# A change to a kernel

A Trainium2 kernel in Tile for eight cores. Each change is traced through the code before it is run; then its result is given, and at the end why.

## The inputs

From the reference program:

~~~python
D_MODEL = 2048
BATCH = 1
SEQ = 512
DEPTH = 1
D_MIX = D_MODEL
D_CONV = D_MIX // 2
CONV_WIDTH = 3
N_HEADS = 8
HEAD_DIM = 128
D_ATTN = N_HEADS * HEAD_DIM
N_KV_HEADS = 2
GQA_GROUP = N_HEADS // N_KV_HEADS
D_KV = N_KV_HEADS * HEAD_DIM
N_BRANCH = 3
CMP_LEN = 32
CMP_STRIDE = 16
CMP_HIDDEN = 256
SLC_LEN = 64
N_SLC = 16
WINDOW = 512
Q_BLOCK = 128
ROPE_THETA = 10000.0
D_FF = 4 * D_MODEL
EPS = 1e-6
FORCE_BONUS = 1e4
D_IN = 3 * D_CONV + D_ATTN + 2 * N_BRANCH * D_KV + N_BRANCH * N_HEADS
kernel_name = "hybrid_shortconv_nsa_adaln_block"
_drawn_inputs = setup_float32
def setup_float32(seed: int = 0) -> dict:
    key = jax.random.key(0)
    ks = jax.random.split(key, 24)
    f32 = jnp.float32
    def nrm(k, shape, s):
        return jax.random.normal(k, shape, f32) * s
    L = DEPTH
    return {
        "x": nrm(ks[0], (BATCH, SEQ, D_MODEL), 1.0),
        "c": nrm(ks[1], (BATCH, D_MODEL), 1.0),
        "w_ada": nrm(ks[2], (L, D_MODEL, 6 * D_MODEL), 0.5 * D_MODEL ** -0.5),
        "b_ada": nrm(ks[3], (L, 6 * D_MODEL), 0.02),
        "norm1_g": 1.0 + nrm(ks[4], (L, D_MODEL), 0.02),
        "w_in": nrm(ks[5], (L, D_MODEL, D_IN), D_MODEL ** -0.5),
        "conv_w": nrm(ks[6], (L, CONV_WIDTH, D_CONV), CONV_WIDTH ** -0.5),
        "conv_b": nrm(ks[7], (L, D_CONV), 0.02),
        "cmp_pe_k": nrm(ks[8], (L, CMP_LEN, HEAD_DIM), 0.1),
        "cmp_pe_v": nrm(ks[9], (L, CMP_LEN, HEAD_DIM), 0.1),
        "cmp_w1_k": nrm(ks[10], (L, CMP_LEN * HEAD_DIM, CMP_HIDDEN), (CMP_LEN * HEAD_DIM) ** -0.5),
        "cmp_w2_k": nrm(ks[11], (L, CMP_HIDDEN, HEAD_DIM), CMP_HIDDEN ** -0.5),
        "cmp_w1_v": nrm(ks[12], (L, CMP_LEN * HEAD_DIM, CMP_HIDDEN), (CMP_LEN * HEAD_DIM) ** -0.5),
        "cmp_w2_v": nrm(ks[13], (L, CMP_HIDDEN, HEAD_DIM), CMP_HIDDEN ** -0.5),
        "gnorm_conv_g": 1.0 + nrm(ks[14], (L, D_CONV), 0.02),
        "gnorm_attn_g": 1.0 + nrm(ks[15], (L, D_ATTN), 0.02),
        "w_out": nrm(ks[16], (L, D_MIX, D_MODEL), D_MIX ** -0.5),
        "norm2_g": 1.0 + nrm(ks[17], (L, D_MODEL), 0.02),
        "w_ff1": nrm(ks[18], (L, D_MODEL, D_FF), D_MODEL ** -0.5),
        "w_ff2": nrm(ks[19], (L, D_FF, D_MODEL), D_FF ** -0.5),
        "normf_g": 1.0 + nrm(ks[20], (D_MODEL,), 0.02),
    }
def setup_float32(seed=0):
    import zlib
    import numpy as np
    out = dict(_drawn_inputs(seed))
    spreads = {}
    factors = {'norm1_g': 7.133,
     'conv_b': 191.53,
     'cmp_pe_k': 8.0,
     'cmp_pe_v': 13.234,
     'gnorm_conv_g': 112.316,
     'gnorm_attn_g': 109.901,
     'norm2_g': 18.091,
     'normf_g': 24.011}
    for name, (base, spread) in spreads.items():
        noise = np.random.default_rng([zlib.crc32(name.encode()), seed]).standard_normal(out[name].shape)
        drawn = base * np.exp(spread * noise) if base else spread * noise
        out[name] = __import__('jax').numpy.asarray(drawn.astype(out[name].dtype))
    for name, factor in factors.items():
        out[name] = (out[name] * factor).astype(out[name].dtype)
    return out
def setup_inputs():
    return {k: jnp.asarray(v).astype(jnp.bfloat16) for k, v in setup_float32(0).items()}
~~~

## The kernel

This version passes the check below. Parts that the changes do not touch are left out, as marked.

~~~python
import numpy as np
import ml_dtypes
import concourse.bass as bass
from concourse import mybir
BF = mybir.dt.bfloat16
F32 = mybir.dt.float32
FP = mybir.dt.float16
ALU = mybir.AluOpType
ACT = mybir.ActivationFunctionType
AX = mybir.AxisListType
EPS = 1e-6
ALL = [list(range(8))]
EIGHT = ("core_a", "core_b", "hbm")
def input_shard_spec():
    return {
        "norm1_g": (None, EIGHT),
        "norm2_g": (None, EIGHT),
        "conv_w": (None, None, EIGHT),
        "conv_b": (None, EIGHT),
        "gnorm_conv_g": (None, EIGHT),
        "gnorm_attn_g": (None, EIGHT),
        "normf_g": (EIGHT,),
# ... lines 23 to 47 left out
def kernel(tc, ins, outs):
    nc = tc.nc
    V, S, G, P, SP = nc.vector, nc.scalar, nc.gpsimd, nc.tensor, nc.sync
    out = outs[0]
    ET = mybir.EngineType
# ... lines 53 to 62 left out
    pidV = V.partition_id()
    chain = []
    def wload(o, i, depth=3):
        ins_ = SP.dma_start(out=o, in_=i)
        if len(chain) >= depth:
            tc.add_manual_dep(
                ins_.ins,
                chain[-depth].ins.name,
                mybir.DependencyInfo(mybir.DependencyClass.Sync, mybir.DependencyReason.DATA),
                reason="dma depth",
            )
        chain.append(ins_)
        return ins_
    pending = []
    def fill(ns):
        t = 0
        while pending and t < ns:
            try:
                t += next(pending[0])
            except StopIteration:
                pending.pop(0)
    def drain(gen):
        if gen in pending:
            while pending[0] is not gen:
                fill(1)
            while pending and pending[0] is gen:
                fill(1)
# ... lines 90 to 93 left out
    ):
        def ps(tag, shape, dt=F32):
            n = {"mm": 2, "s": 3, "t": 2, "o": 1}[tag]
            return PS.tile(shape, dt, tag=tag, bufs=n, name="ps_" + tag)
        ident = K.tile([128, 128], BF, name="ident")
        idf = K.tile([128, 128], F32, name="idf")
        cc = K.tile([128, 2], F32, name="cc")
        mhalf = K.tile([128, 4], F32, name="mhalf")
        ones = K.tile([128, 1], BF, name="ones")
        wff1 = K.tile([128, 16, 1024], BF, name="wff1")
        vec = K.tile([128, 40], F32, name="vec")
        xo = K.tile([128, 4, 256], BF, name="xo")
        g12 = K.tile([128, 2, 256], BF, name="g12")
        nfB = K.tile([128, 256], F32, name="nfB")
        m2 = K.tile([128, 4], F32, name="m2")
        x1 = K.tile([128, 4, 256], F32, name="x1")
        e1 = K.tile([128, 8, 4], F32, name="e1")
        h2p = [K.tile([128, 259], BF, name=f"h2p{c}") for c in range(4)]
        x1b = [K.tile([128, 256], BF, name=f"x1b{c}") for c in range(4)]
        jk2 = K.tile([128, 256], BF, name="jk2")
        V.memset(mhalf[:], -0.5)
        V.memset(ones[:], 1.0)
        def rsq(o, ss, scale, tmp):
            V.tensor_scalar(out=tmp, in0=ss, scalar1=scale, scalar2=EPS, op0=ALU.mult, op1=ALU.add)
            G.tensor_tensor(out=o, in0=tmp, in1=mhalf[:, 0 : o.shape[-1]], op=ALU.pow)
        with tc.sbuf_pool(name="early", bufs=1) as E, tc.sbuf_pool(name="wk", bufs=2) as W:
            tab = E.tile([128, 1280], FP, name="tab")
            msk = E.tile([128, 640], BF, name="msk")
# ... lines 122 to 125 left out
            ycA = E.tile([128, 8, 516], BF, name="ycA")
            yaA = [E.tile([128, 8, 129], BF, name=f"yaA{c}") for c in range(4)]
            wgA = E.tile([128, 8, 48], BF, name="wgA")
            kvA = E.tile([128, 8, 512], FP, name="kvA")
            hidA = E.tile([128, 8, 62], F32, name="hidA")
# ... lines 131 to 138 left out
            def ag(o, i, pat="R p f -> S p R f", a2a=False):
                s = sem.pop(0)
                kw = dict(rearrange=pat) if a2a else dict(repeat=pat)
                inc = cc1.remote_dma_broadcast_einops(o, i, remote_sem=s, **kw)
                cc1.wait_inc(s, inc, acquire=[o])
            crow = E.tile([16, 128], BF, name="crow")
            rows1 = E.tile([14, 128], BF, name="rows1")
            rows2 = E.tile([26, 128], BF, name="rows2")
            ada1 = E.tile([128, 16, 2, 256], BF, tag="b16", bufs=2, name="ada")
            x = E.tile([128, 4, 2048], BF, tag="b16", bufs=2, name="x")
# ... lines 149 to 153 left out
            for h in range(2):
                S.dma_start(out=rows1[6 * h : 6 * h + 6, :], in_=bsrc[h, bass.ds(pidA, 1), :, :])
            def xload(c):
                wload(x[:, c, :], ins["x"][0, c * 128 : (c + 1) * 128, :])
            xload(0)
            pidS = SP.partition_id()
            def ada_load(t, js):
                for kh in range(2):
                    for n, j in enumerate(js):
                        wload(
                            t[:, 8 * kh : 8 * kh + 8, n, :],
                            asrc[:, 8 * kh : 8 * kh + 8, j, bass.ds(pidS * 256, 256)],
                        )
            ada_load(ada1, [0, 1])
            for c in (1, 2, 3):
                xload(c)
            wsrc = ins["w_in"][0, :, :].rearrange("(k p) n -> p k n", p=128)
            wkv = E.tile([128, 16, 256], BF, tag="w8", bufs=2, name="wkv")
# ... lines 172 to 176 left out
            wgp = E.tile([128, 2, 24], BF, name="wgp")
# ... lines 178 to 181 left out
            wqc = [E.tile([128, 16, 128], BF, tag="wqc", bufs=4, name=f"wqc{n}") for n in range(4)]
# ... lines 183 to 185 left out
            def either(out_, k_, v_):
                a_ = SP.dma_start(out=out_, in_=k_, cond=isk)
                b_ = SP.dma_start(out=out_, in_=v_, cond=isv)
                tc.declare_no_dep(b_.ins, a_.ins, reason="only one of the two runs")
            either(rows2[8:24, :], ins["cmp_pe_k"][0, :, :], ins["cmp_pe_v"][0, :, :])
            cw1 = E.tile([128, 16, 256], BF, tag="w8", bufs=2, name="cw1")
# ... lines 192 to 199 left out
            for n, off in ((1, 1024), (2, 2048)):
                for kh in range(2):
# ... lines 202 to 204 left out
                    )
            SP.dma_start(out=msk[:], in_=d_msk[:, 0:640])
            cw2 = E.tile([128, 2, 2, 128], BF, name="cw2")
            for n, nm in enumerate(("cmp_w2_k", "cmp_w2_v")):
                SP.dma_start(out=cw2[:, n, :, :], in_=ins[nm][0, :, :].rearrange("(t p) n -> p t n", p=128))
# ... lines 210 to 213 left out
            ada2 = E.tile([128, 16, 2, 256], BF, tag="b16", bufs=2, name="ada2")
            ada_load(ada2, [2, 5])
            wout = E.tile([128, 16, 256], BF, tag="w8", bufs=2, name="wout")
# ... lines 217 to 219 left out
            ada3 = E.tile([128, 16, 2, 256], BF, tag="b16", bufs=2, name="ada3")
# ... lines 221 to 231 left out
            cT = E.tile([128, 16], F32, name="cT")
            V.tensor_copy(cT[:], pc[:])
            th = E.tile([128, 16], F32, name="th")
            S.activation(th[:], cT[:], ACT.Tanh, scale=0.5)
            V.tensor_scalar(out=th[:], in0=th[:], scalar1=0.5, scalar2=0.5, op0=ALU.mult, op1=ALU.add)
            sc = E.tile([128, 16], FP, name="sc")
# ... lines 238 to 242 left out
            def b_of(j):
                return vec[:, j : j + 7 : 6]
            def gemv(t, pg):
                for kt in range(16):
                    for n in range(2):
                        for h in range(2):
                            P.matmul(
                                pg[:, 2 * n + h : 2 * n + h + 1],
                                lhsT=t[:, kt, n, h * 128 : (h + 1) * 128], rhs=sc[:, kt : kt + 1],
                                start=(kt == 0 and n == 0 and h == 0), stop=(kt == 15 and n == 1 and h == 1),
                            )
                            yield 33
            hT = K.tile([128, 16, 512], FP, tag="hT", name="hT")
            rr = [W.tile([128, 1], F32, bufs=4, name="r") for _ in range(4)]
            xs = {}
            def xsq(c):
                sa = W.tile([128, 1], F32, name="sa")
                sb = W.tile([128, 1], F32, name="sb")
                jk = E.tile([128, 2, 1024], BF, tag="jkz", name="jk")
                S.activation(jk[:, 0, :], x[:, c, 0:1024], ACT.Square, accum_out=sa[:])
                V.scalar_tensor_tensor(
                    out=jk[:, 1, :], in0=x[:, c, 1024:2048], scalar=1.0, in1=x[:, c, 1024:2048],
                    op0=ALU.mult, op1=ALU.mult, accum_out=sb[:],
                )
                tmp = W.tile([128, 1], F32, name="tmp")
                V.tensor_scalar(out=tmp[:], in0=sb[:], scalar1=sa[:], scalar2=None, op0=ALU.add)
                rsq(rr[c][:], tmp[:], 1.0 / 2048, tmp[:])
            def xdg(c):
                dg = W.tile([128, 128], FP, name="dg")
                V.tensor_scalar(out=dg[:], in0=ident[:], scalar1=rr[c][:], scalar2=None, op0=ALU.mult)
                return dg
            def xtrans(c, dg):
                for kq in range(4):
                    pt = ps("mm" if kq % 2 else "s", [128, 4, 128])
                    for k in range(4):
                        kt = 4 * kq + k
                        P.matmul(
                            pt[:, k, :], lhsT=x[:, c, kt * 128 : (kt + 1) * 128], rhs=dg[:],
                            start=True, stop=True,
                        )
                    dst = hT[:, 4 * kq : 4 * kq + 4, c * 128 : (c + 1) * 128]
                    if kq % 2 == 0:
                        S.copy(dst, pt[:])
                    else:
                        V.tensor_copy(dst, pt[:])
            xsq(0)
            xtrans(0, xdg(0))
            pg = ps("t", [128, 4])
            for _ in gemv(ada1, pg):
                pass
            e1p = E.tile([128, 4], F32, name="e1p")
            t1 = E.tile([128, 2], F32, name="t1")
            V.tensor_tensor(out=e1p[:, 2:4], in0=pg[:, 0:2], in1=b_of(0), op=ALU.add)
            V.tensor_tensor(out=t1[:], in0=pg[:, 2:4], in1=b_of(1), op=ALU.add)
            V.scalar_tensor_tensor(
                out=e1p[:, 0:2], in0=t1[:], scalar=1.0, in1=vec[:, 12:14], op0=ALU.add, op1=ALU.mult
            )
            ag(e1[:], e1p[:])
            S.dma_start(out=rows2[0:2, :], in_=ins["norm2_g"][0, :].rearrange("(k p) -> k p", p=128))
            S.dma_start(out=rows2[2:5, :], in_=ins["conv_w"][0, :, :])
            xsq(1)
            xsq(2)
            xtrans(1, xdg(1))
            xsq(3)
            xtrans(2, xdg(2))
            xtrans(3, xdg(3))
# ... lines 309 to 325 left out
            ckv = E.tile([128, 512], FP, tag="c1", name="ckv")
            skv = E.tile([128, 512], FP, tag="c2", name="skv")
# ... lines 328 to 330 left out
            def projg(w, pm):
                for kt in range(16):
                    P.matmul(pm[:], lhsT=w(kt), rhs=hT[:, kt, :], start=(kt == 0), stop=(kt == 15))
                    yield 263
            def steps(g, n=1000):
                for _ in range(n):
                    if next(g, None) is None:
                        return
            def rope1(pm, scale):
                u = W.tile([128, 512], FP, name="u")
                S.activation(u[:], pm[:], ACT.Copy, scale=scale)
                return u
            def rope2(u, co, si, dst):
                pr = ps("t", [128, 512])
                P.matmul(pr[:], lhsT=rotM, rhs=u[:], start=True, stop=True)
                a = W.tile([128, 512], FP, bufs=1, name="ra")
                b = W.tile([128, 512], FP, bufs=1, name="rb")
                V.tensor_tensor(out=a[:], in0=u[:], in1=co, op=ALU.mult)
                V.tensor_tensor(out=b[:], in0=pr[:], in1=si, op=ALU.mult)
                return V.tensor_tensor(out=dst, in0=a[:], in1=b[:], op=ALU.add)
            kvS = E.tile([128, 8, 512], FP, name="kvS")
# ... lines 352 to 362 left out
            pmq = ps("mm", [128, 512])
            gq = projg(lambda kt: wqc[0][:, kt, :], pmq)
            steps(gq, 5)
            kvdone = rope2(u1_, ckv[:], skv[:], kvS[:, 4, :])
            V.tensor_copy(kvS[:, 5:7, :], kvS[:, 4:5, :].to_broadcast([128, 2, 512]))
            S.copy(kvS[:, 7, :], kvS[:, 4, :])
            ag(kvA[:], kvS[:], "R p S f -> S p R f", a2a=True)
            tc.add_manual_dep(
                wb_[0].ins, kvdone.ins.name,
                mybir.DependencyInfo(mybir.DependencyClass.Sync, mybir.DependencyReason.DATA),
                reason="exchange first",
            )
            steps(gq)
            uq = rope1(pmq, 128.0 ** -0.5)
            pv2 = ps("t", [128, 26], BF)
            P.transpose(pv2[:], rows2[:], ident[0:26, 0:26])
            V.tensor_copy(vec[:, 14:40], pv2[:])
            kvc = E.tile([128, 3, 512], FP, name="kvc")
            V.memset(kvc[:, 2, :], 0.0)
            for g in range(2):
                V.tensor_copy(kvc[:, g, 0:496], kvS[:, 4 * g, bass.ds((pidV % 2) * 16, 496)])
            V.tensor_copy(kvc[:, 2, 0:16], vec[:, 22:38])
            wg = E.tile([128, 16, 3], BF, name="wg")
            V.tensor_copy(wg[:], wgA[:].rearrange("p r (h n) -> p (r h) n", h=2)[:, :, bass.ds(pidV * 3, 3)])
            hidS = E.tile([128, 8, 62], F32, name="hidS")
            qT = E.tile([128, 512], FP, name="qT")
            phs = []
            for t in range(2):
# ... lines 391 to 398 left out
                pec = E.tile([128, 1], F32, name=f"pec{t}")
# ... lines 400 to 415 left out
            gate = E.tile([128, 4, 3], F32, name="gate")
            S.activation(gate[:], pgt[:], ACT.Tanh, scale=0.5)
            V.tensor_scalar(out=gate[:], in0=gate[:], scalar1=0.5, scalar2=0.5, op0=ALU.mult, op1=ALU.add)
            vm = E.tile([128, 1], F32, name="vm")
            V.tensor_scalar(out=vm[:], in0=cmpb[:, 0, 0:1], scalar1=0.0, scalar2=None, op0=ALU.is_ge)
            V.tensor_tensor(out=gate[:, 0, 0:1], in0=gate[:, 0, 0:1], in1=vm[:], op=ALU.mult)
            ycp = E.tile([128, 516], BF, name="ycp")
            def conv():
                pm = ps("mm", [128, 512])
                yield from projg(lambda kt: wqc[1][:, kt, :], pm)
                ucs = E.tile([128, 512], BF, tag="c1", name="ucs")
# ... lines 427 to 429 left out
                vpad = E.tile([128, 514], BF, tag="c2", name="vpad")
                V.memset(vpad[:, 0:2], 0.0)
                V.tensor_tensor(out=vpad[:, 2:514], in0=pm[:], in1=ucs[:], op=ALU.mult)
                z = E.tile([128, 512], F32, tag="jkz", name="z")
                V.tensor_scalar(
                    out=z[:], in0=vpad[:, 2:514], scalar1=vec[:, 18:19], scalar2=vec[:, 19:20],
                    op0=ALU.mult, op1=ALU.add,
                )
# ... lines 438 to 447 left out
                ysq = E.tile([128, 512], BF, tag="c1", name="ysq")
# ... lines 449 to 451 left out
            def conv_end():
                yield from ()
                pq = ps("t", [128, 4])
                for c in range(4):
                    P.matmul(
                        pq[:, c : c + 1], lhsT=conv.ysq[:, c * 128 : (c + 1) * 128], rhs=ones[:],
                        start=True, stop=True,
                    )
                V.tensor_copy(ycp[:, 512:516], pq[:])
                ag(ycA[:], ycp[:])
            def mod_g():
                pg = ps("t", [128, 4])
                yield from gemv(ada2, pg)
                gcol = E.tile([128, 6], FP, name="gcol")
# ... lines 466 to 485 left out
            def mod_n2():
                pg = ps("t", [128, 4])
                yield from gemv(ada3, pg)
                V.tensor_tensor(out=m2[:, 2:4], in0=pg[:, 0:2], in1=b_of(3), op=ALU.add)
                t2 = E.tile([128, 2], F32, name="t2")
                V.tensor_tensor(out=t2[:], in0=pg[:, 2:4], in1=b_of(4), op=ALU.add)
                V.scalar_tensor_tensor(
                    out=m2[:, 0:2], in0=t2[:], scalar=1.0, in1=vec[:, 14:16], op0=ALU.add, op1=ALU.mult
                )
            g_conv, g_cend, g_mg, g_n2 = conv(), conv_end(), mod_g(), mod_n2()
            pending += [g_conv]
            kcT = E.tile([128, 128], FP, name="kcT")
            vcm = E.tile([128, 128], FP, name="vcm")
            Gt = E.tile([128, 2, 2, 128], FP, name="Gt")
            def gelu():
                hx = E.tile([128, 2, 62], F32, name="hx")
                ha = E.tile([128, 2, 62], F32, name="ha")
                hb = E.tile([128, 2, 62], F32, name="hb")
                V.tensor_tensor(out=hx[:], in0=hidA[:, 0:4:2, :], in1=hidA[:, 1:4:2, :], op=ALU.add)
                V.tensor_tensor(out=ha[:], in0=hx[:], in1=hx[:], op=ALU.mult)
                V.tensor_scalar(out=ha[:], in0=ha[:], scalar1=0.044715, scalar2=1.0, op0=ALU.mult, op1=ALU.add)
                V.tensor_tensor(out=ha[:], in0=ha[:], in1=hx[:], op=ALU.mult)
                S.activation(hb[:], ha[:], ACT.Tanh, scale=0.7978845608028654)
                V.tensor_scalar(out=hb[:], in0=hb[:], scalar1=0.5, scalar2=0.5, op0=ALU.mult, op1=ALU.add)
                V.memset(Gt[:], 0.0)
                V.tensor_tensor(
                    out=Gt[:, :, :, 0:31], in0=hb[:].rearrange("p k (t j) -> p k t j", t=2),
                    in1=hx[:].rearrange("p k (t j) -> p k t j", t=2), op=ALU.mult,
                )
            def cmp2():
                pk = ps("t", [128, 2, 128])
                for t in range(2):
                    P.matmul(pk[:, 0, :], lhsT=cw2[:, 0, t, :], rhs=Gt[:, 0, t, :], start=(t == 0), stop=(t == 1))
                for t in range(2):
                    P.matmul(pk[:, 1, :], lhsT=Gt[:, 1, t, :], rhs=cw2[:, 1, t, :], start=(t == 0), stop=(t == 1))
                V.tensor_copy(kcT[:], pk[:, 0, :])
                S.copy(vcm[:], pk[:, 1, :])
            kT = {1: kvA[:, 4, :], 2: kvA[:, 6, :]}
            vN = {}
            for b, sl in ((1, 5), (2, 7)):
                vN[b] = E.tile([128, 4, 128], FP, name=f"vN{b}")
            def vtrans():
                for b, sl in ((1, 5), (2, 7)):
                    pt = ps("t", [128, 4, 128], FP)
                    for kb in range(4):
                        P.transpose(pt[:, kb, :], kvA[:, sl, kb * 128 : (kb + 1) * 128], identF)
                    S.copy(vN[b][:], pt[:])
            st = [dict() for _ in range(4)]
            ptc = E.tile([128, 4, 128], BF, name="ptc")
            def a_s(c):
                n = (c + 1) * 128
                d = st[c]
                qc = qT[:, c * 128 : (c + 1) * 128]
                d["nm"] = W.tile([128, 2], F32, name="nm")
                d["rs"] = W.tile([128, 2], F32, name="rs")
                d["p"] = {}
                for b in (1, 2):
                    sp = ps("s", [128, n])
                    if n > 128:
                        P.matmul(sp[:, 0 : n - 128], lhsT=qc, rhs=kT[b][:, 0 : n - 128], start=True, stop=True)
                    P.matmul(sp[:, n - 128 : n], lhsT=qc, rhs=kT[b][:, n - 128 : n], start=True, stop=False)
                    P.matmul(sp[:, n - 128 : n], lhsT=ident[:], rhs=causal, start=False, stop=True)
                    V.tensor_reduce(out=d["nm"][:, b - 1 : b], in_=sp[:], axis=AX.X, op=ALU.max, negate=True)
                    pb = W.tile([128, n], BF, tag=f"pb{b}", name=f"pb{b}")
                    S.activation(
                        pb[:], sp[:], ACT.Exp, bias=d["nm"][:, b - 1 : b], accum_out=d["rs"][:, b - 1 : b]
                    )
                    d["p"][b] = pb
            def a_d(c):
                d = st[c]
                V.reciprocal(d["rs"][:], d["rs"][:])
                V.tensor_tensor(out=d["rs"][:], in0=d["rs"][:], in1=gate[:, c, 1:3], op=ALU.mult)
                d["dg"] = {}
                for b in (1, 2):
                    dg = W.tile([128, 128], BF, tag="dgw", bufs=4, name="dgw")
                    G.tensor_scalar(
                        out=dg[:], in0=ident[:], scalar1=d["rs"][:, b - 1 : b], scalar2=None, op0=ALU.mult
                    )
                    d["dg"][b] = dg
            def a_t(c):
                d = st[c]
                d["pt"] = {}
                for b in (1, 2):
                    pt = ps("t", [128, (c + 1) * 128])
                    for kb in range(c + 1):
                        P.matmul(
                            pt[:, kb * 128 : (kb + 1) * 128], lhsT=d["p"][b][:, kb * 128 : (kb + 1) * 128],
                            rhs=d["dg"][b][:], start=True, stop=True,
                        )
                    pts = E.tile([128, (c + 1) * 128], BF, name=f"pts{c}{b}")
                    if b == 1:
                        V.tensor_copy(pts[:], pt[:])
                    else:
                        S.copy(pts[:], pt[:])
                    d["pt"][b] = pts
            cm = {}
            def x_s():
                sp = ps("s", [128, 4, 128])
                for c in range(4):
                    P.matmul(
                        sp[:, c, :], lhsT=qT[:, c * 128 : (c + 1) * 128], rhs=kcT[:], start=True, stop=False
                    )
                    P.matmul(sp[:, c, :], lhsT=ident[:], rhs=cmpb[:, c, :], start=False, stop=True)
                nm = E.tile([128, 4], F32, name="nmc")
                rs = E.tile([128, 4], F32, name="rsc")
                V.tensor_reduce(out=nm[:], in_=sp[:], axis=AX.X, op=ALU.max, negate=True)
                pc_ = E.tile([128, 4, 128], BF, name="pcmp")
                for c in range(4):
                    S.activation(
                        pc_[:, c, :], sp[:, c, :], ACT.Exp, bias=nm[:, c : c + 1], accum_out=rs[:, c : c + 1]
                    )
                cm["p"], cm["rs"] = pc_, rs
            def x_d():
                rs = cm["rs"]
                V.reciprocal(rs[:], rs[:])
                V.tensor_tensor(out=rs[:], in0=rs[:], in1=gate[:, :, 0], op=ALU.mult)
                cm["dg"] = []
                for c in range(4):
                    dg = W.tile([128, 128], BF, tag="dgc", bufs=4, name="dgc")
                    G.tensor_scalar(out=dg[:], in0=ident[:], scalar1=rs[:, c : c + 1], scalar2=None, op0=ALU.mult)
                    cm["dg"].append(dg)
            def x_t():
                pt = ps("t", [128, 4, 128])
                for c in range(4):
                    P.matmul(pt[:, c, :], lhsT=cm["p"][:, c, :], rhs=cm["dg"][c][:], start=True, stop=True)
                S.copy(ptc[:], pt[:])
            def a_o(c):
                d = st[c]
                po = ps("o", [128, 128])
                P.matmul(po[:], lhsT=vcm[:], rhs=ptc[:, c, :], start=True, stop=False)
                for b in (1, 2):
                    for kb in range(c + 1):
                        P.matmul(
                            po[:], lhsT=vN[b][:, kb, :], rhs=d["pt"][b][:, kb * 128 : (kb + 1) * 128],
                            start=False, stop=(b == 2 and kb == c),
                        )
                d["yap"] = W.tile([128, 129], BF, name="yap")
                d["sq"] = W.tile([128, 128], BF, name="sq")
                S.activation(d["sq"][:], po[:], ACT.Square)
                V.tensor_scalar(
                    out=d["yap"][:, 0:128], in0=po[:], scalar1=vec[:, 21:22], scalar2=None, op0=ALU.mult
                )
            def a_q(c):
                d = st[c]
                pq = ps("o", [128, 1])
                P.matmul(pq[:], lhsT=d["sq"][:], rhs=ones[:], start=True, stop=True)
                V.tensor_copy(d["yap"][:, 128:129], pq[:])
                ag(yaA[c][:], d["yap"][:])
            fill(1500)
            vtrans()
            a_s(0)
            fill(1000)
            a_s(1)
            gelu()
            a_d(0)
            fill(1000)
            cmp2()
            a_t(0)
            fill(700)
            a_s(2)
            a_d(1)
            x_s()
            fill(1200)
            a_t(1)
            fill(800)
            a_d(2)
            a_s(3)
            x_d()
            fill(800)
            a_t(2)
            fill(800)
            x_t()
            a_d(3)
            fill(700)
            a_o(0)
            a_t(3)
            a_q(0)
            a_o(1)
            fill(500)
            a_q(1)
            a_o(2)
            drain(g_conv)
            pending += [g_mg]
            a_q(2)
            a_o(3)
            fill(900)
            steps(g_cend)
            a_q(3)
            drain(g_mg)
            ctx1.__exit__(None, None, None)
            h2T = K.tile([128, 4, 8, 259], BF, tag="hT", name="h2T")
# ... lines 677 to 679 left out
            rc = E.tile([128, 4], F32, name="rc")
            sc4 = E.tile([128, 4], F32, name="sc4")
            tc4 = E.tile([128, 4], F32, name="tc4")
            def o_c(c):
                pw = ps("mm" if c < 2 else "s", [128, 2, 256])
                for R in range(8):
                    P.matmul(
                        pw[:, 0, :], lhsT=ycA[:, R, c * 128 : (c + 1) * 128], rhs=wout[:, R, :],
                        start=(R == 0), stop=(R == 7),
                    )
                u1 = W.tile([128, 256], F32, name="u1")
                st[c]["u1"] = u1
                st[c]["pw"] = pw
            def o_a(c):
                d = st[c]
                pw, u1 = d["pw"], d["u1"]
                for R in range(8):
                    P.matmul(
                        pw[:, 1, :], lhsT=yaA[c][:, R, 0:128], rhs=wout[:, 8 + R, :],
                        start=(R == 0), stop=(R == 7),
                    )
                V.scalar_tensor_tensor(
                    out=u1[:], in0=pw[:, 0, :], scalar=rc[:, c : c + 1], in1=xo[:, c, :], op0=ALU.mult, op1=ALU.add
                )
                V.scalar_tensor_tensor(
                    out=x1b[c][:], in0=pw[:, 1, :], scalar=ra[:, c : c + 1], in1=u1[:], op0=ALU.mult, op1=ALU.add
                )
                with nc.allow_low_precision(reason="partial sum of squares travels as bf16"):
                    S.activation(jk2[:], x1b[c][:], ACT.Square, accum_out=h2p[c][:, 258:259])
                S.copy(h2p[c][:, 128:258:129], m2[:, 2:4])
            def o_x(c):
                d = st[c]
                V.scalar_tensor_tensor(
                    out=x1[:, c, :], in0=d["pw"][:, 1, :], scalar=ra[:, c : c + 1], in1=d["u1"][:],
                    op0=ALU.mult, op1=ALU.add,
                )
            def o_t(c):
                px = ps("t", [128, 2, 128], BF)
                for h in range(2):
                    P.transpose(px[:, h, :], x1b[c][:, h * 128 : (h + 1) * 128], ident[:])
                V.tensor_scalar(
                    out=h2p[c][:, 0:128], in0=px[:, 0, :], scalar1=m2[:, 0:1], scalar2=None, op0=ALU.mult,
                )
                S.activation(h2p[c][:, 129:257], px[:, 1, :], ACT.Copy, scale=m2[:, 1:2])
                ag(h2T[:, c, :, :], h2p[c][:])
            ra = E.tile([128, 4], F32, name="ra1")
            sa4 = E.tile([128, 4], F32, name="sa4")
            ta4 = E.tile([128, 4], F32, name="ta4")
# ... lines 728 to 731 left out
            def ra_of(c):
                V.tensor_reduce(
                    out=sa4[:, c : c + 1], in_=yaA[c][:, :, 128:129].rearrange("p r c -> p c r"),
                    axis=AX.X, op=ALU.add,
                )
                rsq(ra[:, c : c + 1], sa4[:, c : c + 1], 1.0 / 1024, ta4[:, c : c + 1])
# ... lines 738 to 740 left out
            steps(g_n2)
            o_a(0)
            o_c(1)
            o_t(0)
            o_x(0)
            o_a(1)
            o_c(2)
            o_t(1)
            o_x(1)
# ... lines 750 to 752 left out
            o_x(2)
            o_a(3)
# ... lines 755 to 757 left out
        with tc.sbuf_pool(name="late", bufs=1) as L, tc.sbuf_pool(name="wk2", bufs=2) as W:
            wff2 = L.tile([128, 64, 256], BF, name="wff2")
# ... lines 760 to 762 left out
            aT = [L.tile([128, 8, 8, 256], BF, name=f"aT{h}") for h in range(2)]
            fA = [L.tile([128, 8, 257], BF, name=f"fA{c}") for c in range(4)]
            r2B = L.tile([128, 4, 128], F32, name="r2B")
            shw = L.tile([128, 8], F32, name="shw")
            with tc.collective(
                replica_groups=ALL, shared_outs=[t[:] for t in aT] + [t[:] for t in fA], sems=12
            ) as cc1:
                sem = list(cc1.sems)
                def ag2(o, i, pat):
                    s = sem.pop(0)
                    inc = cc1.remote_dma_broadcast_einops(o, i, remote_sem=s, repeat=pat)
                    cc1.wait_inc(s, inc, acquire=[o])
                def r2_of(hf):
                    s2 = W.tile([128, 2], F32, name="s2")
                    r2 = W.tile([128, 2], F32, name="r2")
                    V.tensor_reduce(
                        out=s2[:], in_=h2T[:, 2 * hf : 2 * hf + 2, :, 258], axis=AX.X, op=ALU.add
                    )
                    rsq(r2[:], s2[:], 1.0 / 2048, s2[:])
                    return r2
                def r2_bc(hf, r2):
                    pr = ps("t", [128, 2, 128])
                    for c in range(2):
                        P.matmul(
                            pr[:, c, :], lhsT=r2[:, c : c + 1].to_broadcast([128, 128]), rhs=idf[:],
                            start=True, stop=True,
                        )
                    S.copy(r2B[:, 2 * hf : 2 * hf + 2, :], pr[:])
                def f1(hf, m):
                    w = 129 if hf == 0 else 128
                    pf = ps("mm", [128, 2, w])
                    for kt in range(16):
                        R, h = kt // 2, kt % 2
                        P.matmul(
                            pf[:], lhsT=wff1[:, kt, m * 128 : (m + 1) * 128],
                            rhs=h2T[:, 2 * hf : 2 * hf + 2, R, 129 * h : 129 * h + w],
                            start=(kt == 0), stop=(kt == 15),
                        )
                    return pf
                def f1e(hf, m, pf, dst):
                    if hf == 0:
                        V.tensor_copy(shw[:, m : m + 1], pf[:, 0, 128:129])
                    t = W.tile([128, 2, 128], F32, name="t")
                    V.tensor_tensor(
                        out=t[:], in0=pf[:, :, 0:128], in1=r2B[:, 2 * hf : 2 * hf + 2, :], op=ALU.mult
                    )
                    rl = W.tile([128, 256], F32, name="rl")
                    S.activation(rl[:], t[:].rearrange("p a b -> p (a b)"), ACT.Relu, bias=shw[:, m : m + 1])
                    V.tensor_tensor(out=dst, in0=rl[:], in1=rl[:], op=ALU.mult)
                fold = iter(range(16))
                def fold2():
                    q = next(fold, None)
                    if q is not None:
                        V.tensor_tensor(
                            out=wff2[:, 4 * q : 4 * q + 4, :], in0=wff2[:, 4 * q : 4 * q + 4, :],
                            in1=g12[:, 1:2, :].to_broadcast([128, 4, 256]), op=ALU.mult,
                        )
                for hf in range(2):
                    r2 = r2_of(hf)
                    for mp in range(4):
                        ap_ = W.tile([128, 2, 256], BF, tag="ap", bufs=3, name="ap")
                        for m in range(2):
                            pf = f1(hf, 2 * mp + m)
                            if mp == 0 and m == 0:
                                r2_bc(hf, r2)
# ... lines 828 to 835 left out
                for c in range(4):
# ... lines 837 to 844 left out
                    tt = W.tile([128, 256], F32, name="tt")
                    V.tensor_tensor(out=tt[:], in0=pf[:], in1=x1[:, c, :], op=ALU.add)
                    fp = W.tile([128, 257], BF, name="fp")
                    jk3 = W.tile([128, 256], BF, name="jk3")
# ... lines 849 to 852 left out
                    sf = W.tile([128, 1], F32, name="sf")
                    rf = W.tile([128, 1], F32, name="rf")
# ... lines 855 to 859 left out
                    for q in range(2):
                        fo = W.tile([128, 4, 256], BF, bufs=4, name="fo")
# ... lines 862 to 870 left out
~~~

## The check

Each version is built for the chip and then run in the instruction-level simulator with its race detector on. The run must end, and the outputs must be finite and agree with the reference within bounds. A version can fail by a data race, a semaphore race, a deadlock, NaN or inf, wrong values, a read of memory that it has not written, or a refusal by the build. The simulator fills memory that was never written with NaN and refuses most reads of bytes that still belong to an earlier tile. Tile gives a tile its slot at its first write; tiles of one tag take their slots in the order in which the code first writes them, while other ready work may be reordered; a deadlock over slots is found when the kernel is built.

## Change 1, to the kernel above

~~~diff
--- before.py
+++ after.py
@@ -156,6 +156,7 @@
             def xload(c):
                 wload(x[:, c, :], ins["x"][0, c * 128 : (c + 1) * 128, :])
             xload(0)
+            xload(1)
             pidS = SP.partition_id()
             def ada_load(t, js):
                 for kh in range(2):
@@ -165,7 +166,7 @@
                             asrc[:, 8 * kh : 8 * kh + 8, j, bass.ds(pidS * 256, 256)],
                         )
             ada_load(ada1, [0, 1])
-            for c in (1, 2, 3):
+            for c in (2, 3):
                 xload(c)
             wsrc = ins["w_in"][0, :, :].rearrange("(k p) n -> p k n", p=128)
             wkv = E.tile([128, 16, 256], BF, tag="w8", bufs=2, name="wkv")
@@ -204,13 +205,13 @@
                         wsrc[:, 8 * kh : 8 * kh + 8, bass.ds(off + pidS * 128, 128)],
                     )
             SP.dma_start(out=msk[:], in_=d_msk[:, 0:640])
-            cw2 = E.tile([128, 2, 2, 128], BF, name="cw2")
-            for n, nm in enumerate(("cmp_w2_k", "cmp_w2_v")):
-                SP.dma_start(out=cw2[:, n, :, :], in_=ins[nm][0, :, :].rearrange("(t p) n -> p t n", p=128))
             wb_ = [
                 wload(wqc[3][:, 8 * kh : 8 * kh + 8, :], wsrc[:, 8 * kh : 8 * kh + 8, bass.ds(pidS * 128, 128)])
                 for kh in range(2)
             ]
+            cw2 = E.tile([128, 2, 2, 128], BF, name="cw2")
+            for n, nm in enumerate(("cmp_w2_k", "cmp_w2_v")):
+                SP.dma_start(out=cw2[:, n, :, :], in_=ins[nm][0, :, :].rearrange("(t p) n -> p t n", p=128))
             ada2 = E.tile([128, 16, 2, 256], BF, tag="b16", bufs=2, name="ada2")
             ada_load(ada2, [2, 5])
             wout = E.tile([128, 16, 256], BF, tag="w8", bufs=2, name="wout")
@@ -254,14 +255,13 @@
                             yield 33
             hT = K.tile([128, 16, 512], FP, tag="hT", name="hT")
             rr = [W.tile([128, 1], F32, bufs=4, name="r") for _ in range(4)]
-            xs = {}
-            def xsq(c):
+            jk = E.tile([128, 2048], BF, tag="jkz", name="jk")
+            def xsq(c, na=1088):
                 sa = W.tile([128, 1], F32, name="sa")
                 sb = W.tile([128, 1], F32, name="sb")
-                jk = E.tile([128, 2, 1024], BF, tag="jkz", name="jk")
-                S.activation(jk[:, 0, :], x[:, c, 0:1024], ACT.Square, accum_out=sa[:])
+                S.activation(jk[:, 0:na], x[:, c, 0:na], ACT.Square, accum_out=sa[:])
                 V.scalar_tensor_tensor(
-                    out=jk[:, 1, :], in0=x[:, c, 1024:2048], scalar=1.0, in1=x[:, c, 1024:2048],
+                    out=jk[:, na:2048], in0=x[:, c, na:2048], scalar=1.0, in1=x[:, c, na:2048],
                     op0=ALU.mult, op1=ALU.mult, accum_out=sb[:],
                 )
                 tmp = W.tile([128, 1], F32, name="tmp")
@@ -286,23 +286,23 @@
                     else:
                         V.tensor_copy(dst, pt[:])
             xsq(0)
+            pg = ps("t", [128, 4])
+            e1p = E.tile([128, 4], F32, name="e1p")
+            t1 = E.tile([128, 2], F32, name="t1")
             xtrans(0, xdg(0))
-            pg = ps("t", [128, 4])
+            xsq(1)
+            S.dma_start(out=rows2[0:2, :], in_=ins["norm2_g"][0, :].rearrange("(k p) -> k p", p=128))
+            S.dma_start(out=rows2[2:5, :], in_=ins["conv_w"][0, :, :])
+            xtrans(1, xdg(1))
             for _ in gemv(ada1, pg):
                 pass
-            e1p = E.tile([128, 4], F32, name="e1p")
-            t1 = E.tile([128, 2], F32, name="t1")
             V.tensor_tensor(out=e1p[:, 2:4], in0=pg[:, 0:2], in1=b_of(0), op=ALU.add)
             V.tensor_tensor(out=t1[:], in0=pg[:, 2:4], in1=b_of(1), op=ALU.add)
             V.scalar_tensor_tensor(
                 out=e1p[:, 0:2], in0=t1[:], scalar=1.0, in1=vec[:, 12:14], op0=ALU.add, op1=ALU.mult
             )
             ag(e1[:], e1p[:])
-            S.dma_start(out=rows2[0:2, :], in_=ins["norm2_g"][0, :].rearrange("(k p) -> k p", p=128))
-            S.dma_start(out=rows2[2:5, :], in_=ins["conv_w"][0, :, :])
-            xsq(1)
             xsq(2)
-            xtrans(1, xdg(1))
             xsq(3)
             xtrans(2, xdg(2))
             xtrans(3, xdg(3))
@@ -362,25 +362,27 @@
             u1_ = rope1(pm1, 1.0)
             pmq = ps("mm", [128, 512])
             gq = projg(lambda kt: wqc[0][:, kt, :], pmq)
-            steps(gq, 5)
-            kvdone = rope2(u1_, ckv[:], skv[:], kvS[:, 4, :])
+            steps(gq, 2)
+            rope2(u1_, ckv[:], skv[:], kvS[:, 4, :])
             V.tensor_copy(kvS[:, 5:7, :], kvS[:, 4:5, :].to_broadcast([128, 2, 512]))
             S.copy(kvS[:, 7, :], kvS[:, 4, :])
             ag(kvA[:], kvS[:], "R p S f -> S p R f", a2a=True)
+            steps(gq)
+            uq = rope1(pmq, 128.0 ** -0.5)
+            Gt = E.tile([128, 2, 2, 128], FP, name="Gt")
+            G.memset(Gt[:], 0.0)
+            kvc = E.tile([128, 3, 512], FP, name="kvc")
+            V.memset(kvc[:, 2, :], 0.0)
+            for g in range(2):
+                kvdone = V.tensor_copy(kvc[:, g, 0:496], kvS[:, 4 * g, bass.ds((pidV % 2) * 16, 496)])
             tc.add_manual_dep(
                 wb_[0].ins, kvdone.ins.name,
                 mybir.DependencyInfo(mybir.DependencyClass.Sync, mybir.DependencyReason.DATA),
                 reason="exchange first",
             )
-            steps(gq)
-            uq = rope1(pmq, 128.0 ** -0.5)
             pv2 = ps("t", [128, 26], BF)
             P.transpose(pv2[:], rows2[:], ident[0:26, 0:26])
             V.tensor_copy(vec[:, 14:40], pv2[:])
-            kvc = E.tile([128, 3, 512], FP, name="kvc")
-            V.memset(kvc[:, 2, :], 0.0)
-            for g in range(2):
-                V.tensor_copy(kvc[:, g, 0:496], kvS[:, 4 * g, bass.ds((pidV % 2) * 16, 496)])
             V.tensor_copy(kvc[:, 2, 0:16], vec[:, 22:38])
             wg = E.tile([128, 16, 3], BF, name="wg")
             V.tensor_copy(wg[:], wgA[:].rearrange("p r (h n) -> p (r h) n", h=2)[:, :, bass.ds(pidV * 3, 3)])
@@ -431,10 +433,7 @@
                 V.memset(vpad[:, 0:2], 0.0)
                 V.tensor_tensor(out=vpad[:, 2:514], in0=pm[:], in1=ucs[:], op=ALU.mult)
                 z = E.tile([128, 512], F32, tag="jkz", name="z")
-                V.tensor_scalar(
-                    out=z[:], in0=vpad[:, 2:514], scalar1=vec[:, 18:19], scalar2=vec[:, 19:20],
-                    op0=ALU.mult, op1=ALU.add,
-                )
+                S.activation(z[:], vpad[:, 2:514], ACT.Identity, bias=vec[:, 19:20], scale=vec[:, 18:19])
                 yield 0
                 for k in (1, 0):
                     V.scalar_tensor_tensor(
@@ -496,21 +495,20 @@
             pending += [g_conv]
             kcT = E.tile([128, 128], FP, name="kcT")
             vcm = E.tile([128, 128], FP, name="vcm")
-            Gt = E.tile([128, 2, 2, 128], FP, name="Gt")
             def gelu():
                 hx = E.tile([128, 2, 62], F32, name="hx")
                 ha = E.tile([128, 2, 62], F32, name="ha")
-                hb = E.tile([128, 2, 62], F32, name="hb")
                 V.tensor_tensor(out=hx[:], in0=hidA[:, 0:4:2, :], in1=hidA[:, 1:4:2, :], op=ALU.add)
                 V.tensor_tensor(out=ha[:], in0=hx[:], in1=hx[:], op=ALU.mult)
-                V.tensor_scalar(out=ha[:], in0=ha[:], scalar1=0.044715, scalar2=1.0, op0=ALU.mult, op1=ALU.add)
-                V.tensor_tensor(out=ha[:], in0=ha[:], in1=hx[:], op=ALU.mult)
-                S.activation(hb[:], ha[:], ACT.Tanh, scale=0.7978845608028654)
-                V.tensor_scalar(out=hb[:], in0=hb[:], scalar1=0.5, scalar2=0.5, op0=ALU.mult, op1=ALU.add)
-                V.memset(Gt[:], 0.0)
-                V.tensor_tensor(
-                    out=Gt[:, :, :, 0:31], in0=hb[:].rearrange("p k (t j) -> p k t j", t=2),
-                    in1=hx[:].rearrange("p k (t j) -> p k t j", t=2), op=ALU.mult,
+                V.scalar_tensor_tensor(
+                    out=ha[:], in0=ha[:], scalar=1.0 / 0.044715, in1=hx[:], op0=ALU.add, op1=ALU.mult
+                )
+                S.activation(ha[:], ha[:], ACT.Tanh, scale=0.7978845608028654 * 0.044715)
+                return hx, ha
+            def gelu2(hx, ha):
+                V.scalar_tensor_tensor(
+                    out=Gt[:, :, :, 0:31], in0=ha[:].rearrange("p k (t j) -> p k t j", t=2), scalar=1.0,
+                    in1=hx[:].rearrange("p k (t j) -> p k t j", t=2), op0=ALU.add, op1=ALU.mult,
                 )
             def cmp2():
                 pk = ps("t", [128, 2, 128])
@@ -518,8 +516,8 @@
                     P.matmul(pk[:, 0, :], lhsT=cw2[:, 0, t, :], rhs=Gt[:, 0, t, :], start=(t == 0), stop=(t == 1))
                 for t in range(2):
                     P.matmul(pk[:, 1, :], lhsT=Gt[:, 1, t, :], rhs=cw2[:, 1, t, :], start=(t == 0), stop=(t == 1))
-                V.tensor_copy(kcT[:], pk[:, 0, :])
-                S.copy(vcm[:], pk[:, 1, :])
+                S.activation(kcT[:], pk[:, 0, :], ACT.Copy, scale=0.5)
+                S.activation(vcm[:], pk[:, 1, :], ACT.Copy, scale=0.5)
             kT = {1: kvA[:, 4, :], 2: kvA[:, 6, :]}
             vN = {}
             for b, sl in ((1, 5), (2, 7)):
@@ -558,7 +556,7 @@
                 d["dg"] = {}
                 for b in (1, 2):
                     dg = W.tile([128, 128], BF, tag="dgw", bufs=4, name="dgw")
-                    G.tensor_scalar(
+                    V.tensor_scalar(
                         out=dg[:], in0=ident[:], scalar1=d["rs"][:, b - 1 : b], scalar2=None, op0=ALU.mult
                     )
                     d["dg"][b] = dg
@@ -602,7 +600,7 @@
                 cm["dg"] = []
                 for c in range(4):
                     dg = W.tile([128, 128], BF, tag="dgc", bufs=4, name="dgc")
-                    G.tensor_scalar(out=dg[:], in0=ident[:], scalar1=rs[:, c : c + 1], scalar2=None, op0=ALU.mult)
+                    V.tensor_scalar(out=dg[:], in0=ident[:], scalar1=rs[:, c : c + 1], scalar2=None, op0=ALU.mult)
                     cm["dg"].append(dg)
             def x_t():
                 pt = ps("t", [128, 4, 128])
@@ -622,54 +620,53 @@
                 d["yap"] = W.tile([128, 129], BF, name="yap")
                 d["sq"] = W.tile([128, 128], BF, name="sq")
                 S.activation(d["sq"][:], po[:], ACT.Square)
-                V.tensor_scalar(
-                    out=d["yap"][:, 0:128], in0=po[:], scalar1=vec[:, 21:22], scalar2=None, op0=ALU.mult
-                )
+                S.activation(d["yap"][:, 0:128], po[:], ACT.Copy, scale=vec[:, 21:22])
             def a_q(c):
                 d = st[c]
                 pq = ps("o", [128, 1])
                 P.matmul(pq[:], lhsT=d["sq"][:], rhs=ones[:], start=True, stop=True)
                 V.tensor_copy(d["yap"][:, 128:129], pq[:])
                 ag(yaA[c][:], d["yap"][:])
-            fill(1500)
+            pending += [g_cend, g_mg]
+            fill(500)
             vtrans()
             a_s(0)
-            fill(1000)
+            fill(900)
             a_s(1)
-            gelu()
             a_d(0)
-            fill(1000)
+            fill(600)
+            a_t(0)
+            ge = gelu()
+            fill(900)
+            a_d(1)
+            gelu2(*ge)
+            a_s(2)
+            fill(500)
             cmp2()
-            a_t(0)
-            fill(700)
-            a_s(2)
-            a_d(1)
+            a_t(1)
+            fill(900)
             x_s()
-            fill(1200)
-            a_t(1)
-            fill(800)
             a_d(2)
             a_s(3)
+            fill(900)
+            a_t(2)
             x_d()
-            fill(800)
-            a_t(2)
-            fill(800)
+            fill(900)
+            a_d(3)
             x_t()
-            a_d(3)
+            fill(500)
+            a_t(3)
+            a_o(0)
+            fill(500)
+            a_o(1)
+            a_q(0)
+            fill(500)
+            a_o(2)
+            a_q(1)
+            fill(500)
+            a_o(3)
+            a_q(2)
             fill(700)
-            a_o(0)
-            a_t(3)
-            a_q(0)
-            a_o(1)
-            fill(500)
-            a_q(1)
-            a_o(2)
-            drain(g_conv)
-            pending += [g_mg]
-            a_q(2)
-            a_o(3)
-            fill(900)
-            steps(g_cend)
             a_q(3)
             drain(g_mg)
             ctx1.__exit__(None, None, None)
@@ -680,6 +677,14 @@
             rc = E.tile([128, 4], F32, name="rc")
             sc4 = E.tile([128, 4], F32, name="sc4")
             tc4 = E.tile([128, 4], F32, name="tc4")
+            def r2_of(hf):
+                s2 = K.tile([128, 2], F32, name=f"s2{hf}")
+                r2 = K.tile([128, 2], F32, name=f"r2{hf}")
+                V.tensor_reduce(
+                    out=s2[:], in_=h2T[:, 2 * hf : 2 * hf + 2, :, 258], axis=AX.X, op=ALU.add
+                )
+                rsq(r2[:], s2[:], 1.0 / 2048, s2[:])
+                return r2
             def o_c(c):
                 pw = ps("mm" if c < 2 else "s", [128, 2, 256])
                 for R in range(8):
@@ -687,7 +692,10 @@
                         pw[:, 0, :], lhsT=ycA[:, R, c * 128 : (c + 1) * 128], rhs=wout[:, R, :],
                         start=(R == 0), stop=(R == 7),
                     )
-                u1 = W.tile([128, 256], F32, name="u1")
+                u1 = x1[:, c, :]
+                V.scalar_tensor_tensor(
+                    out=u1, in0=pw[:, 0, :], scalar=rc[:, c : c + 1], in1=xo[:, c, :], op0=ALU.mult, op1=ALU.add
+                )
                 st[c]["u1"] = u1
                 st[c]["pw"] = pw
             def o_a(c):
@@ -699,10 +707,7 @@
                         start=(R == 0), stop=(R == 7),
                     )
                 V.scalar_tensor_tensor(
-                    out=u1[:], in0=pw[:, 0, :], scalar=rc[:, c : c + 1], in1=xo[:, c, :], op0=ALU.mult, op1=ALU.add
-                )
-                V.scalar_tensor_tensor(
-                    out=x1b[c][:], in0=pw[:, 1, :], scalar=ra[:, c : c + 1], in1=u1[:], op0=ALU.mult, op1=ALU.add
+                    out=x1b[c][:], in0=pw[:, 1, :], scalar=ra[:, c : c + 1], in1=u1, op0=ALU.mult, op1=ALU.add
                 )
                 with nc.allow_low_precision(reason="partial sum of squares travels as bf16"):
                     S.activation(jk2[:], x1b[c][:], ACT.Square, accum_out=h2p[c][:, 258:259])
@@ -710,7 +715,7 @@
             def o_x(c):
                 d = st[c]
                 V.scalar_tensor_tensor(
-                    out=x1[:, c, :], in0=d["pw"][:, 1, :], scalar=ra[:, c : c + 1], in1=d["u1"][:],
+                    out=x1[:, c, :], in0=d["pw"][:, 1, :], scalar=ra[:, c : c + 1], in1=d["u1"],
                     op0=ALU.mult, op1=ALU.add,
                 )
             def o_t(c):
@@ -738,20 +743,21 @@
             for c in range(4):
                 ra_of(c)
             o_c(0)
+            o_c(1)
             steps(g_n2)
             o_a(0)
-            o_c(1)
+            o_a(1)
             o_t(0)
-            o_x(0)
-            o_a(1)
             o_c(2)
             o_t(1)
+            o_x(0)
             o_x(1)
             o_a(2)
             o_c(3)
             o_t(2)
+            o_a(3)
             o_x(2)
-            o_a(3)
+            r2a = r2_of(0)
             o_t(3)
             o_x(3)
             ctx2.__exit__(None, None, None)
@@ -772,14 +778,6 @@
                     s = sem.pop(0)
                     inc = cc1.remote_dma_broadcast_einops(o, i, remote_sem=s, repeat=pat)
                     cc1.wait_inc(s, inc, acquire=[o])
-                def r2_of(hf):
-                    s2 = W.tile([128, 2], F32, name="s2")
-                    r2 = W.tile([128, 2], F32, name="r2")
-                    V.tensor_reduce(
-                        out=s2[:], in_=h2T[:, 2 * hf : 2 * hf + 2, :, 258], axis=AX.X, op=ALU.add
-                    )
-                    rsq(r2[:], s2[:], 1.0 / 2048, s2[:])
-                    return r2
                 def r2_bc(hf, r2):
                     pr = ps("t", [128, 2, 128])
                     for c in range(2):
@@ -818,13 +816,16 @@
                             in1=g12[:, 1:2, :].to_broadcast([128, 4, 256]), op=ALU.mult,
                         )
                 for hf in range(2):
-                    r2 = r2_of(hf)
                     for mp in range(4):
                         ap_ = W.tile([128, 2, 256], BF, tag="ap", bufs=3, name="ap")
+                        if hf == 0 and mp == 1:
+                            r2b = r2_of(1)
                         for m in range(2):
                             pf = f1(hf, 2 * mp + m)
-                            if mp == 0 and m == 0:
-                                r2_bc(hf, r2)
+                            if hf == 0 and mp == 0 and m == 0:
+                                r2_bc(0, r2a)
+                            if hf == 0 and mp == 3 and m == 0:
+                                r2_bc(1, r2b)
                             f1e(hf, 2 * mp + m, pf, ap_[:, m, :])
                             if hf == 1:
                                 fold2()
~~~

### Trace

1. The hunks, in order.
   - x loads: `xload(1)` moves ahead of `ada_load(ada1, [0, 1])` (`x`, `ada1`, tag b16).
   - `cw2` loads move behind `wb_` on SP.
   - `jk` becomes one tile (tag jkz), split at 1088; `xs = {}` is removed.
   - `pg` is declared earlier (PSUM tag t), and xsq(1), xtrans(1) and two `rows2` DMAs precede the gemv.
   - `kvdone` becomes the second `kvc` copy, behind `steps(gq)`; `Gt` is zeroed earlier, on G.
   - `z` is made by ScalarE Identity.
   - `gelu` is split and refolded, with 0.5 moved into `kcT` and `vcm`.
   - `dgw` and `dgc` move from G to V; `yap` moves to S.
   - g_cend and g_mg join `pending`, and the attention calls are reordered.
   - `u1` becomes `x1[:, c, :]`, written in `o_c`; the o_* calls are reordered.
   - `r2_of` moves out, with K tiles s20, r20, s21, r21; `r2_bc` moves.

2. Tag b16. `xload(0)` still makes the first write of `x`, then `ada1`. `ada2` and `ada3` wait for those two tiles, whose printed readers are xsq/xtrans and gemv(ada1). None of these needs a later load, so slot reuse cannot cycle. The chain is only three deep and always points backwards.

3. The SP wait. `wb_[0]` waits for `kvdone`, which is now later in the code. Could `kvdone` need something behind `wb_` on SP, such as `cw2`, `ada2`, `wout` or `ada3`? The copy reads `kvS[:, 4 * g, ...]`: slot 4 comes from rope2, and slot 0 is made in a left-out part before it. Ahead of it are `steps(gq)`, which reads `wqc[0]`, and V memset of `kvc[:, 2, :]`. The `rows2` transpose and its `vec` copy stand after `kvdone`. `cw2` is read only in `cmp2`. The dependency therefore runs one way, as far as printed lines show.

4. xsq. S writes `jk[:, 0:1088]` and V writes `jk[:, 1088:2048]`: 2176 and 1920 bytes, 4096 in all, as 2 x 1024 bf16 was. The two reads of `x` cover 0..2047 once, so sa + sb is the same sum. All four trips share one tile, and each engine's rewrite falls on its own part. `z` (2048 bytes, same tag) is first written in conv, after the last xsq. No visible line reads `xs`.

5. `pg`. Its first write is the first gemv matmul, after xtrans(1), which uses tags mm and s. Only the first gemv matmul has `start`; the bank belongs to `pg` alone, so no other group clears its bits.

6. `kvc` and `Gt`. Row 2 of `kvc` is zeroed, then columns 0:16 are copied from `vec[:, 22:38]` after pv2; rows 0 and 1 get 0:496. The writes and later reads are the same ones. `Gt` is fully zeroed by G in SBUF, which is legal, then gelu2 writes j 0:31, then cmp2 reads all 128 columns. These are tracked accesses to one tile.

7. Arithmetic of gelu. ha = (h² + 1/0.044715)·h; times 0.79788·0.044715 this is 0.79788·(h + 0.044715·h³), the old argument. Gt = (tanh + 1)·h, twice the old value; both `kcT` and `vcm` are scaled by 0.5. Could fp16 overflow? h would have to be near 32000; the keys have RMS of the order of norm1_g's 7 and w1 has scale 4096^-0.5, so h is tens at most. The values hold.

8. conv's `z`. ACTIVATE computes func(scale·in + bias), as the Trainium skill states for ScalarE, with [128,1] pointers allowed; Identity gives vpad·vec18 + vec19, the old expression. `yap` uses Copy with a per-partition scale, reading PSUM and writing SBUF, which ScalarE may do. V replaces G for the diagonals, with SBUF operands and fp32 scalars.

9. Pending. The list is [g_conv, g_cend, g_mg]. g_cend runs only after g_conv raises StopIteration, so `conv.ysq` exists (its setting is left out). conv_end yields nothing, so its first `next` emits the matmuls and the `ycA` exchange. `drain(g_mg)` empties anything before it, so both have run before `ctx1.__exit__`. Each `ag` pops its own semaphore, and the order is the same Python order on all cores, so no count mixes.

10. PSUM tag t, two slots. mod_g's `pg` may stay live across several calls. Could a_t, cmp2 or x_t then starve? Each needs one t tile at a time: it is written, copied to SBUF, and freed. `pg`'s remaining gemv matmuls need only `ada2` and `sc`. One free slot suffices; mod_g's tail is left out, but calls complete between fills, so no partly written t tile is held by them.

11. Attention tags, by hand.
    - nm/rs (2): a_s(2) needs chunk 0's rs, last read by a_d(0), which is earlier; a_s(3) needs chunk 1's, and a_d(1) is earlier.
    - pb1/pb2 (2): a_s(2) needs a_t(0), earlier; a_s(3) needs a_t(1), earlier.
    - dgw (4): a_d(2) reuses chunk 0's after a_t(0); a_d(3) reuses chunk 1's after a_t(1).
    - yap/sq (2): a_o(2) comes after a_q(0), a_o(3) after a_q(1).
    - o (1): each po is read by S into sq and yap before the next write.
    - x_s follows cmp2; x_t follows x_d; a_o(0) follows x_t, and a_o(3) follows a_t(3). Every reader comes after its writer.

12. Output stage. o_c(0) and o_c(1) take both mm slots; o_c(2), o_c(3) take s. `o_c` has V read `pw[:, 0, :]`, then o_a's first matmul writes `pw[:, 1, :]` in the same bank. The Trainium skill calls same-bank access by two engines a collision; Tile orders same-bank pairs within a tensor, so V's read ends first. The start flag clears bits only, and group 0 is complete, so its data stays. `x1[:, c, :]` holds the partial sum; o_a reads it for `x1b`, then o_x rewrites it in place, elementwise. For c = 0..3 o_x(c) follows o_a(c). `rc` is computed in left-out lines, which must precede o_c(0); the space between `ta4` and `ra_of` is where they fit. m2 comes from `steps(g_n2)`, before o_a(0).

13. r2. r2_of(0) reads column 258 of chunks 0 and 1, acquired through o_t(0) and o_t(1), both earlier. V may wait there for peers, but each peer reaches its o_t(1) without needing this core's o_t(3), so there is no ring. r2_of(1) at mp 1 reads chunks 2 and 3, sent before ctx2 closes. The names s20/r20 and s21/r21 keep the halves apart, and K outlives early. `r2_bc(0, r2a)` precedes the first f1e; `r2_bc(1, r2b)` at mp 3 precedes all hf 1 uses of `r2B[:, 2:4, :]`. K's growth is four tiny tiles, while `u1` and `hb` are gone.

14. Weighing. No step ended in a fault. The riskiest new access is the V read of `pw[:, 0, :]` beside the PE write of `pw[:, 1, :]`, closed by the same-tile bank ordering; next is the later `kvdone`, closed by `kvc` needing only `kvS`. What remains uncertain is the unseen tail of mod_g and the placing of `rc`. The forecast is a pass.

Verdict before the run: it passes the check (chance of passing: 86 in 100).

### Result

The version passed the check.

## Why change 1 passed

A near version deadlocked:

~~~text
concourse.bass_interp.DeadlockException: Deadlock detected!
Tile u1_1258 (needed by I-1259, InstTensorScalarPtr from kernel.py::696) is waiting for a slot of tag 'u1' (without tag= or offset=, a tile's tag is its name) of pool 'wk' (bufs=2); all of that tag's slots are held by u1_1138, u1_1149.
If the tiles on a line above must be live at the same time, raise bufs= for their tag or give some of them another tag.
Core 0, ins I-1263, InstTensorScalarPtr from kernel.py::725 deadlocked waiting for instruction I-1259, InstTensorScalarPtr from kernel.py::696 to start in instruction I-1263
[cut]
~~~

From that version to this one:

~~~diff
--- before.py
+++ after.py
@@ -693,7 +693,7 @@
                         start=(R == 0), stop=(R == 7),
                     )
-                u1 = W.tile([128, 256], F32, name="u1")
+                u1 = x1[:, c, :]
                 V.scalar_tensor_tensor(
-                    out=u1[:], in0=pw[:, 0, :], scalar=rc[:, c : c + 1], in1=xo[:, c, :], op0=ALU.mult, op1=ALU.add
+                    out=u1, in0=pw[:, 0, :], scalar=rc[:, c : c + 1], in1=xo[:, c, :], op0=ALU.mult, op1=ALU.add
                 )
                 st[c]["u1"] = u1
@@ -708,5 +708,5 @@
                     )
                 V.scalar_tensor_tensor(
-                    out=x1b[c][:], in0=pw[:, 1, :], scalar=ra[:, c : c + 1], in1=u1[:], op0=ALU.mult, op1=ALU.add
+                    out=x1b[c][:], in0=pw[:, 1, :], scalar=ra[:, c : c + 1], in1=u1, op0=ALU.mult, op1=ALU.add
                 )
                 with nc.allow_low_precision(reason="partial sum of squares travels as bf16"):
@@ -716,5 +716,5 @@
                 d = st[c]
                 V.scalar_tensor_tensor(
-                    out=x1[:, c, :], in0=d["pw"][:, 1, :], scalar=ra[:, c : c + 1], in1=d["u1"][:],
+                    out=x1[:, c, :], in0=d["pw"][:, 1, :], scalar=ra[:, c : c + 1], in1=d["u1"],
                     op0=ALU.mult, op1=ALU.add,
                 )
~~~

The place that could most easily break is the life of `u1` after the reordering. In the changed code `o_c(0)`, `o_c(1)` and `o_c(2)` all write their `u1` before `o_x(0)`, the last reader of chunk 0's, is issued.

In the near version each `o_c` took `W.tile([128, 256], F32, name="u1")` from pool `wk`, `bufs=2`. The message says the third tile, `u1_1258`, waits for a slot while `u1_1138` and `u1_1149` hold both. Only `o_c` makes the tile, so those are chunks 0 and 1; their release needs `o_x(0)` and `o_x(1)`, written after `o_c(2)`. The message names the next link: I-1263 waits for I-1259 to start. Tiles of one tag get slots at first write, a slot frees only after its tile's last access (here the read in `o_x`), and here VectorE keeps the written order (`tc.manual_schedule`, in left-out lines), so `o_x(0)` cannot pass the waiting write of `o_c(2)` and the build finds a cycle.

`u1 = x1[:, c, :]` removes the tag. `x1` is one K tile with a separate column range for each chunk, and `o_x(c)` overwrites that range in place after `o_a(c)` has read it. In the kernel before the change, `u1` was first written in `o_a`, and `o_x(0)` came before `o_a(1)` and `o_x(1)` before `o_a(2)`; that order kept two slots enough. The deciding rule is the stated check and the message, with V's instructions held in the written order by `tc.manual_schedule`.

The trace in hindsight. Step 12 decided it: `x1[:, c, :]` holds the partial sum and o_x rewrites it after o_a. It did not ask whether the old two-slot `u1` would have survived the new order; step 13 only counts `u1` as space saved.

The orders that step 11 lists hold in the code. 

Left-out lines carried step 9 (`conv.ysq`), step 10 (mod_g's tail) and step 12 (`rc`), the last placed by a guess; step 7's fp16 range was an estimate. The pass settles for the simulator the doubts about `kvdone`, tag t and `rc`; it settles nothing about the chip.

To carry over. When a reordering issues producers further ahead of the last reader, count the live tiles of each tag against its `bufs` at every first write, and check that a buffer put in its place has separate ranges and is overwritten only after its other readers.
